# A change to a kernel

A Trainium2 kernel in raw Bass. Each change is traced through the code before it is run; then its result is given, and at the end why.

## The inputs

From the reference program:

~~~python
D_MODEL = 1024
BATCH = 1
SEQ = 512
DEPTH = 2
PLE_DIM = 256
HEAD_DIM = 64
SB_WIDTH = D_MODEL // 4
SB_HEADS = SB_WIDTH // HEAD_DIM
MLA_WIDTH = D_MODEL // 2
MLA_HEADS = MLA_WIDTH // HEAD_DIM
MLA_NOPE_DIM = 64
MLA_ROPE_DIM = 32
MLA_V_DIM = HEAD_DIM
MLA_Q_RANK = 384
MLA_KV_RANK = 256
CONV_WIDTH = D_MODEL // 4
CONV_K = 3
MIX_WIDTH = SB_WIDTH + MLA_WIDTH + CONV_WIDTH
IN_SIZES = (SB_WIDTH, SB_WIDTH, SB_WIDTH,
            MLA_Q_RANK, MLA_KV_RANK, MLA_ROPE_DIM,
            CONV_WIDTH, CONV_WIDTH, CONV_WIDTH)
IN_WIDTH = sum(IN_SIZES)
D_FF = 2816
Q_BLOCK = 128
ROPE_BASE = 10000.0
EPS = 1e-6
NEG_INF = -1e30
N_HEADS_A = 12
N_KV_A = 4
IDX_HEADS = 8
IDX_DIM = 64
IDX_ROPE_DIM = 32
TOPK_MAX = 256
DIL_PATTERNS = ((128, 1), (512, 4), (2048, 16))
HEADS_PER_DIL = 4
N_MEM_HEADS = 4
MEM_TOKENS = 256
D_FF_2 = ((8 * D_MODEL // 3 + 255) // 256) * 256
BLK = 128
ROPE_THETA = 10000.0
NEG = -1e30
A_IN = sum(A_SIZES)
B_IN = sum(B_SIZES)
def setup_inputs(seed=0):
    out = dict(first_inputs(seed))
    for name, value in second_inputs(seed + 1).items():
        if name != "x":
            out[name + "_2"] = value
    return out
def setup_inputs(seed=0):
    import zlib
    import numpy as np
    out = dict(_drawn_inputs(seed))
    spreads = {}
    factors = {'g_mla_q': 6.565,
     'g_mla_kv': 4.512,
     'g_ple_pre': 3.488,
     'l0_norm_mix_2': 7.922,
     'l0_norm_mem_2': 8.0,
     'l0_norm_ffn_2': 7.766,
     'l1_norm_mix_2': 8.0,
     'l1_norm_mem_2': 22.373,
     'l1_norm_ffn_2': 21.551}
    for name, (base, spread) in spreads.items():
        noise = np.random.default_rng([zlib.crc32(name.encode()), seed]).standard_normal(out[name].shape)
        drawn = base * np.exp(spread * noise) if base else spread * noise
        out[name] = __import__('jax').numpy.asarray(drawn.astype(out[name].dtype))
    for name, factor in factors.items():
        out[name] = (out[name] * factor).astype(out[name].dtype)
    return out
~~~

## The kernel

This version passes the check below. Parts that the changes do not touch are left out, as marked.

~~~python
from contextlib import ExitStack, contextmanager
import numpy as np
import concourse.bass as bass
from concourse import mybir
P = 128
D, S, DEPTH = 1024, 512, 2
KD = D // P
QB = S // P
PLE = 256
HD = 64
FF = 2816
KF = FF // P
QR, KVR = 384, 256
KQ, KKV = QR // P, KVR // P
MH, NOPE, ROPE = 8, 64, 32
MQ = NOPE + ROPE
SBH = 4
# ... lines 18 to 24 left out
TAKEN = -3e38
TILES = 8
# ... lines 27 to 30 left out
AHEAD = 8
IN_A, IN_DSA, IN_DIL = 18, 18, 20
# ... lines 33 to 35 left out
V_MQ, V_MKV, V_CONV = 64, 67, 69
# ... lines 37 to 40 left out
C_ID, C_TRI, C_ONEN, C_PMLA, C_PFULL, C_PIDX = range(0, 6 * P, P)
NC_F = 6 * P
M_STRICT, M_BAND, M_CAUSAL, M_DIL16 = 0, P, 2 * P, 3 * P
NM = 4 * P
# ... lines 45 to 64 left out
    def full(self, s, k=1):
        self.items[s.name] = self.items.get(s.name, 0) + k
        return self._value(s) + self.credit.get(s.name, 0)
    def room(self, s, k=1):
        self.items[s.name] = self.items.get(s.name, 0) + k
        return self._value(s)
    def now(self, s):
        return self._value(s) + self.credit.get(s.name, 0)
    @contextmanager
    def loop(self, n):
        self.calls += 1
        key = (str(self.e.engine), self.calls)
        self.e.nop(nofuse=True)
        with self.e.Fori(0, n) as i:
            before = dict(self.items)
            self.loops.append((i, self.trips.get(key, {})))
            yield i
            self.loops.pop()
        per = {s: v - before.get(s, 0) for s, v in self.items.items()}
        self.trips[key] = per
        for s, v in per.items():
            self.items[s] = before.get(s, 0) + n * v
def program(nc, A, trips):
    ctx = ExitStack()
    at = [-(-nc.sbuf_base // 32) * 32]
# ... lines 90 to 94 left out
    def sb(name, shape, dt=F32, offset=None):
        n = int(np.prod(shape[1:])) * (2 if dt == BF16 else 4)
        o = region(-(-n // 32) * 32) if offset is None else offset
        return nc.alloc_sbuf_tensor_at(name, list(shape), dt, offset=o)
    KB = 1024
    X = sb("X", [P, KD, S])
    HHo, HLo = region(16 * KB), region(16 * KB)
    HH = sb("HH", [P, KD, S], F32R, offset=HHo)
    HL = sb("HL", [P, KD, S], F32R, offset=HLo)
    slot_at = [region(8 * KB) for _ in range(RING)]
    RS = sb("RS", [P, S])
    RY = sb("RY", [P, S])
    YSS = sb("YSS", [P, S])
# ... lines 108 to 110 left out
    T = sb("T", [P, 2, S], offset=To)
    MRAW = sb("MRAW", [P, NM], offset=To)
    Yo = region(16 * KB)
    Y = sb("Y", [P, KD, S], offset=Yo)
    GS, US = Y[:, 0:2], Y[:, 2:4]
    cf = sb("cf", [P, NC_F])
    mb = sb("mb", [P, NM], BF16)
# ... lines 118 to 120 left out
    tabM = sb("tabM", [P, 2, S])
# ... lines 122 to 125 left out
    WIT = sb("WIT", [P, QB, IDXH])
# ... lines 127 to 130 left out
    WH = [sb(f"WH{j}", [P, TILES * P], F32R, offset=o + 4 * KB) for j, o in enumerate(slot_at)]
    HIDH = sb("HIDH", [P, KF, S], F32R, offset=ar)
    HIDL = sb("HIDL", [P, KF, S], F32R, offset=ar + KF * 2 * KB)
    PROJ = sb("PROJ", [P, 20, S], offset=ar)
    QM = sb("QM", [P, MH, S], offset=ar + 40 * KB)
# ... lines 136 to 139 left out
    CH = sb("CH", [P, KQ + KKV, S], F32R, offset=ar + 56 * KB)
    CL = sb("CL", [P, KQ + KKV, S], F32R, offset=ar + 66 * KB)
# ... lines 142 to 144 left out
    VT = sb("VT", [P, 3, QB, 4 * HD], offset=ar + 76 * KB)
    VTM = VT[:, 1:3].rearrange("p a b c -> p (a b c)").rearrange("p (b c) -> p b c", b=QB)
    VMEM = {"dsa": sb("VMEMa", [P, MB, 4 * HD], offset=ar + 80 * KB), "dil": sb("VMEMb", [P, MB, 4 * HD], offset=ar + 48 * KB)}
    exch = sb("exch", [P, NE], offset=ar + 44 * KB)
    ST = sb("ST", [P, 2, 2, 4 * QB], offset=ar + 44 * KB + 1088)
    XT = sb("XT", [P, 2, 2, 4 * QB], offset=ar + 44 * KB + 1344)
    XD = sb("XD", [P, 2, 2, 4 * QB], offset=ar + 44 * KB + 1600)
    XM = sb("XM", [P, 2, QB, 2 * 4 * QB], offset=ar + 44 * KB + 1856)
    XN = sb("XN", [P, 2, 4 * QB], offset=ar + 44 * KB + 2880)
    XF = sb("XF", [P, 2, 4 * QB], offset=ar + 44 * KB + 3008)
# ... lines 155 to 165 left out
    PRT = {"mla": sb("PRTa", [P, 4 * S], offset=SQo)}
    PRT["dsa"] = PRT["dil"] = PRT["mem_dsa"] = PRT["mem_dil"] = sb("PRTb", [P, 8 * S], offset=HHo)
    SBE = sb("SBE", [P, 3, S], offset=Yo)
    SBL = sb("SBL", [P, 10 * P], offset=Yo + 6 * KB)
# ... lines 170 to 175 left out
    PA, PB, PC, PD = (ctx.enter_context(nc.psum_tensor(f"ps{x}", [P, 2, S], F32)) for x in "ABCD")
    MS_Y, MS_X = PD[:, 0], PD[:, 1]
    credit = {}
    def sem(name, start=0):
        credit[name] = start
        return ctx.enter_context(nc.semaphore(name))
    landed = [sem(f"w_landed{j}") for j in range(RING + 2)]
    w_hi = sem("w_hi")
    w_split = sem("w_split")
    piece_used = sem("piece_used", AHEAD)
# ... lines 186 to 202 left out
    pj_done = sem("pj_done", 2)
    vt_ready, vt_done = sem("vt_ready"), sem("vt_done", 2)
    z_ready, zl_ready, zsp_ready, e_ready, w_ready = map(sem, ("z_ready", "zl_ready", "zsp_ready", "e_ready", "w_ready"))
    sbo_ready = sem("sbo_ready")
    cv_ready = sem("cv_ready")
# ... lines 208 to 218 stand in the diff
    xm_ready, x_got, x_taken, xd_ready, xe_ready = map(sem, ("xm_ready", "x_got", "x_taken", "xd_ready", "xe_ready"))
    p_in, p_ready = sem("p_in"), sem("p_ready")
# ... lines 221 to 226 left out
    ident, tri, onen = cf[:, C_ID:C_ID + P], cf[:, C_TRI:C_TRI + P], cf[:, C_ONEN:C_ONEN + P]
    W_AT = DEPTH * NV
# ... lines 229 to 242 stand in the diff
                for half in range(2):
                    r = slice(64 * half, 64 * half + 64)
                    kv = 2 * (c // 3) + half
                    n = (b + 1) * P
                    yield 2 * c + half, PROJ[r, c, b * P:(b + 1) * P], \
                        [(PROJ[r, 6 + c // 3, 0:n], SEL[b][:, :], 0, 0, n)], \
# ... lines 249 to 283 left out
    def score_bank(which, i):
        return (PA, PB)[i % 4 // 2][:, i % 2]
# ... lines 286 to 291 left out
    def turned(which, pair, block):
        at = pair % turned_slots(which) * 2 * S + block * P
# ... lines 294 to 299 left out
        return [(g, min(4, blocks - g)) for g in range(0, blocks, 4)]
    def pairs_of(which):
# ... lines 302 to 309 stand in the diff
            return [(PROJ[:, c], P, tabF, C_PFULL) for c in range(8)]
        return [(PROJ[:, 6 * g + c], P, tabF, C_PFULL) for g in range(3) for c in range(4)]
    def v_list(which):
        if which == "sb":
            return [([PROJ[:, C_SV + c, b * P:(b + 1) * P] for b in range(QB)], VT[:, 0, :, c * P:(c + 1) * P]) for c in range(2)]
        if which == "mla":
            return [([PROJ[:, C_SV + c, b * P:(b + 1) * P] for b in range(QB)], VTM[:, :, c * P:(c + 1) * P]) for c in range(4)]
        if which == "dsa":
            return [([PROJ[:, 8 + c, b * P:(b + 1) * P] for b in range(QB)], VT[:, 0, :, c * P:(c + 1) * P]) for c in range(2)]
        if which in ("mem_dsa", "mem_dil"):
            return [([KVM[:, 2 + c, b * P:(b + 1) * P] for b in range(MB)], VMEM[which[4:]][:, :, c * P:(c + 1) * P]) for c in range(2)]
        out = [([PROJ[:, 4 + c, b * P:(b + 1) * P] for b in range(QB)], VT[:, 0, :, c * P:(c + 1) * P]) for c in range(2)]
        for g in (1, 2):
            out += [([PROJ[:, 6 * g + 4 + c, b::QB] for b in range(QB)], VT[:, g, :, c * P:(c + 1) * P]) for c in range(2)]
        return out
# ... lines 325 to 329 left out
    SB_UNITS = [(h, b) for h in range(SBH) for b in reversed(range(QB))]
# ... lines 331 to 335 left out
    def _(sp):
        n = Counts(sp, credit, trips)
        turn = 0
# ... lines 339 to 381 left out
        turn = 0
# ... lines 383 to 388 left out
        def ring(pieces, tiles=TILES):
# ... lines 390 to 393 left out
        def rounds(pieces, tiles=TILES):
# ... lines 395 to 432 left out
    def _(pe):
# ... lines 434 to 440 left out
        def piece(slot, out, hi, lo, tiles, start=True, stop=True, cols=(0, P), first_tile=0, done=piece_used):
            for t in range(tiles):
                w = slice((first_tile + t) * P + cols[0], (first_tile + t) * P + cols[1])
                pe.matmul(out, WH[slot][:, w], hi[:, t], start=start and t == 0, stop=False)
                pe.matmul(out, WL[slot][:, w], hi[:, t], start=False, stop=False)
                mm = pe.matmul(out, WH[slot][:, w], lo[:, t], start=False, stop=stop and t == tiles - 1)
            if done is not None:
                mm.then_inc(done, 1)
# ... lines 449 to 493 left out
        def whole(out, slot=None):
            slot = next_slot() if slot is None else slot
            pe.wait_ge(w_split, n.full(w_split))
            piece(slot, out, HH, HL, KD)
# ... lines 498 to 536 left out
        def embed():
            pe.wait_ge(p_ready, n.full(p_ready, 2))
            for m in range(KD):
                if m % 4 == 0:
                    slot = next_slot()
# ... lines 542 to 546 left out
        def output_room(normed):
            if normed:
                pe.wait_ge(out_free, n.room(out_free))
            else:
                pe.wait_ge(x_ready, n.full(x_ready) - 2)
        def mean_square_y():
# ... lines 553 to 555 left out
            pe.matmul(MS_Y, onen, SQ[:, 1], start=False, stop=True).then_inc(ms_ready, 1)
        def squares(k, width=S, out=MS_X, some=None):
            for i in some or range(k):
                pe.wait_ge(sq_ready, n.full(sq_ready))
                pe.matmul(out[:, 0:width], onen, SQ[:, i % 2, 0:width],
                          start=i == 0, stop=i == k - 1).then_inc(sq_used, 1)
        def project_mix():
            first_four([mix_bank(p) for p in range(4)])
            whole(mix_bank(4), RING)
# ... lines 565 to 574 stand in the diff
            pe.wait_ge(em_done, n.now(em_done))
            for g in range(2, KD):
                if g >= 4:
                    pe.wait_ge(pj_done, n.now(pj_done) + g - 1)
# ... lines 579 to 587 stand in the diff
            pe.wait_ge(vt_done, n.room(vt_done))
# ... lines 589 to 603 stand in the diff
                h, b = SB_UNITS[u]
                pe.wait_ge(zsp_ready, n.full(zsp_ready))
                for k in range(b, QB):
                    o = sb_bank(b)[:, (k - b) * P:]
                    mm = pe.matmul(o, tri if k == b else onen, SBL[:, sb_at(k):sb_at(k) + sb_w(k)], start=False,
                                   stop=k == QB - 1, skip_group_check=True)
                mm.then_inc(e_ready, 1)
            def pv(h):
                pe.wait_ge(w_ready, w_base + QB * (h + 1))
                for b in range(QB):
                    o = PD[64 * (h % 2):64 * (h % 2) + 64, h // 2, b * P:S]
# ... lines 615 to 642 stand in the diff
            pe.wait_ge(pt_done, n.now(pt_done))
            rotate(rope_list(which))
        def rotate(ropes):
            for v, (src, rows, tab, perm) in enumerate(ropes):
                pe.wait_ge(rot_done, n.room(rot_done))
                pe.matmul(PC[0:rows, v % 2], cf[0:rows, perm:perm + rows], src[0:rows], start=True, stop=True).then_inc(rot_ready, 1)
        def dil_scores():
            pe.wait_ge(rot_done, n.now(rot_done))
            pe.wait_ge(pj_done, n.now(pj_done))
            base = n.now(p_exp)
            tokens = v_list("mem_dil") + v_list("dil")
            for j, (c, b) in enumerate(DIL_PAIRS):
# ... lines 655 to 665 left out
                for x in range(2):
                    pe.matmul(dil_bank(j, x)[:, dil_first(b):2 * P], identb[:], mb[:, M_BAND + dil_first(b):M_CAUSAL + P],
                              start=False, stop=True, skip_group_check=True)
                    mm = pe.matmul(dil_bank(j, x)[:, 2 * P:S], identb[:], mb[:, M_CAUSAL:M_DIL16 + P],
# ... lines 670 to 673 left out
        def dil_exchange():
            pe.wait_ge(xm_ready, n.full(xm_ready))
            for layout, at in ((0, E_TO_STEP), (1, E_TO_BLOCK)):
                mm = pe.matmul(MS_X[:, layout * P:(layout + 1) * P], exch[:, at:at + P], XM[:, layout].rearrange("p r n -> p (r n)"),
                               start=layout == 0, stop=layout == 1, skip_group_check=True)
            mm.then_inc(x_got, 1)
        def dil_weigh():
            base, out_base = n.now(pt_done), n.now(ol_ready)
            turns, weighed = 0, 0
            for j in range(len(DIL_PAIRS) + 2):
# ... lines 684 to 692 left out
                if j >= 2:
                    c, b = DIL_PAIRS[j - 2]
                    blocks = dil_turns(j - 2)
                    if j == 2:
                        pe.wait_ge(ol_ready, out_base)
                    weighed += len(groups(len(blocks)))
                    pe.wait_ge(pt_done, base + weighed)
                    for i in sorted(range(len(blocks)), key=lambda i: (blocks[i][1], blocks[i][0])):
                        x, k = blocks[i]
                        v, cols = dil_values(c, b, x, k)
                        at = dil_turned_at(j - 2, i)
                        mm = pe.matmul(PD[64 * x:64 * x + 64, c, cols], v, PRT["dil"][:, at:at + P], start=b == 0 and k == 1,
                                       stop=b == QB - 1 and k == 3, skip_group_check=True)
                    mm.then_inc(pv_done, 1)
            n.room(pt_done, turns)
            n.full(ol_ready, 2)
        def attend(which):
            pairs = pairs_of(which)
# ... lines 711 to 717 stand in the diff
                if j >= ahead or which == "mem_dil":
                    pe.wait_ge(p_exp, exp_base + 2 * (j - ahead) + 2)
                last = len(pairs[j][0][2]) - 1
# ... lines 721 to 728 stand in the diff
                        if mask is not None:
                            mm = pe.matmul(score_bank(which, 2 * j + x)[:, at_mask:at_mask + mask.shape[-1]], identb[:], mask,
                                           start=False, stop=True, skip_group_check=True)
                mm.then_inc(s_ready, 1)
            def turn_pair(j):
# ... lines 734 to 736 left out
                for g, m in groups(len(blocks)):
                    pe.wait_ge(pt_done, n.room(pt_done))
                    for b in range(m):
                        t = pe.transpose(PC[:, turns % 2, b * P:(b + 1) * P], blocks[g + b], ident)
                    t.then_inc(pt_ready, 1)
# ... lines 742 to 747 stand in the diff
                pe.wait_ge(pt_done, turned_base + weighed)
                blocks = len(pairs[j][0][3])
                for b in range(blocks):
                    for x, (h, q, segs, values, cols) in enumerate(pairs[j]):
                        o = PD[64 * x:64 * x + 64, (h // 2) % 2, cols]
                        mm = pe.matmul(o, values[b], turned(which, j, x * blocks + b), start=b == 0, stop=b == blocks - 1,
                                       skip_group_check=True)
                mm.then_inc(pv_done, 1)
# ... lines 756 to 768 left out
        def out_projection(which, normed=True):
# ... lines 770 to 780 left out
        def next_piece(p, between=None):
            pe.wait_ge(pj_done, n.room(pj_done))
            pe.wait_ge(w_split, n.full(w_split))
            slot = next_slot()
# ... lines 785 to 788 left out
        def project_dsa():
# ... lines 790 to 810 left out
            ropes = rope_list("idx")
# ... lines 812 to 826 left out
        def project_dil():
# ... lines 828 to 831 left out
            ropes = rope_list("dil")
# ... lines 833 to 839 left out
        def memory_heads():
            pe.wait_ge(ch_ready, n.full(ch_ready, KD))
            pe.wait_ge(cl_ready, n.full(cl_ready, KD))
            for c in range(4):
                pe.wait_ge(pj_done, n.room(pj_done))
                pe.wait_ge(w_split, n.full(w_split))
                piece(next_slot(), PA[:, c % 2, 0:MEM], NH, NL, KD)
        pe.wait_ge(cf_in, 16)
        with n.loop(DEPTH):
# ... lines 849 to 862 stand in the diff
            n.full(x_ready, 2 * KD)
            project_gates()
# ... lines 865 to 896 left out
    def _(act):
# ... lines 898 to 913 left out
        def rstd(src, out, size, ready, extra=0.0, w=S):
# ... lines 915 to 942 left out
        def squares(chunks, bank, size, out, extra=0.0, w=S):
            for k, c in enumerate(chunks):
                act.wait_ge(sq_used, n.room(sq_used))
                act.activation(SQ[:, k % 2, 0:w], c, ACT.Square).then_inc(sq_ready, 1)
            act.wait_ge(sq_used, n.now(sq_used))
            rstd(bank, out, size, rc_ready, extra, w)
# ... lines 949 to 995 left out
        def to_tokens(which):
            for v, tokens in enumerate(v_list(which)):
                to_token(tokens, v)
# ... lines 999 to 1018 left out
        def dil_weigh():
            used_base, turns = n.now(pv_done), 0
            for j in range(len(DIL_PAIRS) + 2):
                if j < len(DIL_PAIRS):
                    if j >= 4:
                        act.wait_ge(pv_done, used_base + j - 3)
                    for g, m in groups(len(dil_turns(j))):
                        at = dil_turned_at(j, g)
# ... lines 1027 to 1034 left out
        def stick_breaking():
# ... lines 1036 to 1050 left out
                    act.wait_ge(sbo_ready, n.full(sbo_ready))
                act.activation(SBW[:, sb_at(b):sb_at(b) + sb_w(b)], sb_bank(b), ACT.Exp).then_inc(w_ready, 1)
            sp_base = n.now(zsp_ready)
# ... lines 1054 to 1061 stand in the diff
                act.activation(HH[:, c], PD[:, c], ACT.Copy).then_inc(oh_ready, 1)
        def attend(which):
            pairs = pairs_of(which)
# ... lines 1065 to 1073 left out
            def copy_turned(j):
# ... lines 1075 to 1078 left out
                for g, m in groups(pair_blocks(pairs[j])):
                    at = j % slots * 2 * S + g * P
                    act.wait_ge(pt_ready, n.full(pt_ready))
                    act.activation(PRT[which][:, at:at + m * P], PC[:, turns % 2, 0:m * P], ACT.Copy).then_inc(pt_done, 1)
                    turns += 1
            for j in range(len(pairs) + late + 1):
# ... lines 1085 to 1090 left out
                if j - late > 0 and (j - late) % 4 == 0:
                    c = (j - late - 1) // 4
                    act.wait_ge(pv_done, used_base + j - late)
                    act.activation(OH[which][:, O_AT[which] + c], PD[:, c % 2], ACT.Copy).then_inc(oh_ready, 1)
# ... lines 1095 to 1098 left out
        with n.loop(DEPTH) as layer:
            act.wait_ge(vec_ok, n.full(vec_ok))
# ... lines 1101 to 1118 stand in the diff
            ffn(layer=layer)
            residual(lambda k: v_col(V_PRE_PLE + k), embedding=True)
            n.full(piece_used, KD)
            tables_for(ACT.Sigmoid)
            for m in range(KD):
                act.wait_ge(pj_done, n.full(pj_done))
                act.nop(nofuse=True)
                act.activation(T[:, m % 2], T[:, m % 2], ACT.Sigmoid).then_inc(sg_ready, 1)
# ... lines 1127 to 1132 left out
        for kind in ("dsa", "dil"):
# ... lines 1134 to 1143 left out
            if kind == "dsa":
                act.wait_ge(vt_ready, n.full(vt_ready))
                act.activation(WIT[:], PC[:, 0].rearrange("p (b c) -> p b c", c=P)[:, :, 0:IDXH],
                               ACT.Copy, scale=float(IDXH ** -0.5 * HD ** -0.5)).then_inc(vt_done, 1)
                for i, (b, h) in enumerate(LOGITS):
                    w = (b + 1) * P
                    act.wait_ge(lg_ready, n.full(lg_ready))
                    act.wait_ge(lr_used, n.room(lr_used))
                    act.activation(T[:, i % 2, 0:w], PB[:, i % 2, 0:w], ACT.Relu).then_inc(lr_ready, 1)
# ... lines 1153 to 1161 left out
            n.full(piece_used, KD if kind == "dsa" else KD // 2)
            pre_norm(lambda k: w_col((W_FFN0 if kind == "dsa" else W_FFN1) + k))
            ffn(False)
            pre_norm((lambda k: w_col(W_MIX1 + k)) if kind == "dsa" else None)
# ... lines 1166 to 1172 stand in the diff
        def step(ins):
            ins.then_inc(dve_step, 1)
            dve.wait_ge(dve_step, n.full(dve_step))
        def low_part(k, gain):
            dve.wait_ge(hh_ready, n.full(hh_ready))
            dve.scalar_tensor_tensor(out=HL[:, k], in0=X[:, k], scalar=gain(k), in1=HH[:, k],
                                     op0=ALU.mult, op1=ALU.subtract).then_inc(hl_ready, 1)
            n.full(hl_ready)
        def residual(post, gain):
            dve.wait_ge(ry_ready, n.full(ry_ready))
            for k in range(KD):
                if k > 0:
                    dve.wait_ge(x_ready, n.now(x_ready))
                dve.scalar_tensor_tensor(out=MS_X, in0=Y[:, k], scalar=v_col(post + k), in1=MS_Y,
                                         op0=ALU.mult, op1=ALU.mult).then_inc(dve_step, 1)
# ... lines 1188 to 1200 left out
        def plain_residual(per, gain):
            def sum_square(k):
# ... lines 1203 to 1207 left out
                ins = dve.tensor_tensor(Y[:, 0], Y[:, 0], Y[:, k], ALU.add)
# ... lines 1209 to 1231 left out
        def ffn(normed=True, embedding=False):
# ... lines 1233 to 1250 left out
            if embedding:
                dve.wait_ge(p_ready, n.full(p_ready))
                dve.tensor_tensor(PL[:], PRAW[:], PH[:], ALU.subtract).then_inc(p_ready, 1)
# ... lines 1254 to 1260 left out
        def outputs(tabs=()):
# ... lines 1262 to 1264 left out
                    angle(inv, tab, (m - 1) % 2)
                add_squares(m)
# ... lines 1267 to 1284 stand in the diff
                dve.wait_ge(zl_ready, n.full(zl_ready))
                if u >= QB and u % QB == 0:
# ... lines 1287 to 1304 stand in the diff
        def low_of(src, c, which="mla"):
            dve.wait_ge(oh_ready, n.full(oh_ready))
            dve.tensor_tensor(OL[which][:, c], src, OH[which][:, c], ALU.subtract).then_inc(ol_ready, 1)
        def convolution_step(c, k):
            b, g, h = PROJ[:, C_CONV + c], PROJ[:, C_CONV + 2 + c], PROJ[:, C_CONV + 4 + c]
            y = T[:, c]
            tap = lambda k: v_col(V_CONV + 2 * k + c)
            if k > 0:
                dve.wait_ge(dve_step, n.now(dve_step))
            if k == 0:
                ins = dve.tensor_tensor(g, g, h, ALU.mult)
            elif k == 1:
                ins = dve.tensor_scalar(y, g, tap(2), None, ALU.mult)
            elif k == 2:
                ins = dve.scalar_tensor_tensor(out=y[:, 1:], in0=g[:, :S - 1], scalar=tap(1), in1=y[:, 1:], op0=ALU.mult, op1=ALU.add)
            elif k == 3:
                ins = dve.scalar_tensor_tensor(out=y[:, 2:], in0=g[:, :S - 2], scalar=tap(0), in1=y[:, 2:], op0=ALU.mult, op1=ALU.add)
            else:
                dve.tensor_tensor(y, y, b, ALU.mult).then_inc(cv_ready, 1)
# ... lines 1324 to 1352 stand in the diff
            done = 0
            def some_of_selection():
                nonlocal done
                if done < half_rounds:
                    half_round(2 * TOPK // 8 - half_rounds + done)
                    done += 1
            def peak(j):
                at = 2 * j % 8
# ... lines 1361 to 1364 left out
            def normalize(j):
                at = 2 * j % 8
# ... lines 1367 to 1498 left out
        for ins in (dve.memset(lnsc[:], float(np.log(MQ ** -0.5))),
                    dve.tensor_copy(mb[:], MRAW[:]), dve.tensor_copy(identb[:], ident)):
            ins.then_inc(dve_step, 1)
            n.full(dve_step)
        dve.wait_ge(dve_step, n.now(dve_step))
        with n.loop(DEPTH) as layer:
            dve.wait_ge(hl_ready, n.now(hl_ready))
            dve.nop(nofuse=True)
            dve.tensor_scalar(VL[:, 0:16], VALL[:, bass.ds(layer * NV, 16)], 0.5, None, ALU.mult)
            dve.tensor_scalar(VL[:, 16:], VALL[:, bass.ds(layer * NV + 16, NV - 16)], 1.0, None, ALU.mult).then_inc(vec_ok, 1)
            dve.wait_ge(vec_ok, n.full(vec_ok))
            ffn()
            dve.wait_ge(tab_ok, n.full(tab_ok, 2))
# ... lines 1512 to 1521 stand in the diff
            residual(V_POST_MIX, lambda k: v_col(V_PRE2 + k))
            ffn(embedding=True)
            n.full(tab_ok, 4)
            residual(V_POST2, lambda k: v_col(V_PRE_PLE + k))
            n.full(piece_used, 2)
# ... lines 1527 to 1529 left out
            for m in range(KD):
                dve.wait_ge(piece_used, n.full(piece_used))
                dve.nop(nofuse=True)
                dve.tensor_tensor(T[:, m % 2], PC[:, m] if m < 2 else PA[:, m % 2], RS[:], ALU.mult).then_inc(pj_done, 1)
# ... lines 1534 to 1538 left out
                dve.tensor_tensor(Y[:, m], T[:, m % 2], PROJ[:, m], ALU.mult).then_inc(yb_ready, 1)
            n.full(ysq_ready)
            residual(V_POST_PLE, lambda k: v_col(V_NEXT + k))
        for kind in ("dsa", "dil"):
            dve.wait_ge(rs_ready, n.full(rs_ready))
            if kind == "dsa":
# ... lines 1545 to 1547 left out
                ropes = rope_list("idx")
# ... lines 1549 to 1571 left out
            else:
# ... lines 1573 to 1575 left out
                ropes = rope_list("dil")
# ... lines 1577 to 1591 left out
        for k in range(KD):
            dve.scalar_tensor_tensor(out=Y[:, k], in0=X[:, k], scalar=w_col(W_FINAL + k), in1=RS[:],
                                     op0=ALU.mult, op1=ALU.mult).then_inc(yb_ready, 1)
def constants():
    cf = np.zeros((P, NC_F), np.float32)
    k = np.arange(P)
    cf[k, C_ID + k] = 1
# ... lines 1599 to 1605 stand in the diff
                cf[s + half + i, c + s + i] = -1
                cf[s + i, c + s + half + i] = 1
                inv[s + i, col] = inv[s + half + i, col] = f[i]
    m = np.zeros((P, NM), np.float32)
    exch = np.zeros((P, NE), np.float32)
    q, key = k[:, None], k[None, :]
# ... lines 1612 to 1620 left out
def tiles(w, m, width=P):
    return w[:, m * P:m * P + width].reshape(-1, P, width).transpose(1, 0, 2)
def weight_stream(a):
    out = np.zeros((PIECES, P, TILES, P), np.float32)
    at = 0
    def put(*parts):
        nonlocal at
        t = 0
        for w in parts:
            out[at, :, t:t + w.shape[1], :w.shape[2]] = w
            t += w.shape[1]
        at += 1
    def ffn(gate, up, down):
# ... lines 1634 to 1636 left out
        for m in range(KD):
            t = tiles(down, m)
            for q in range(3):
                put(t[:, 8 * q:8 * q + DOWN[q]])
    for l in range(DEPTH):
        ffn(a["w1_gate"][l], a["w1_up"][l], a["w1_down"][l])
# ... lines 1643 to 1662 stand in the diff
        for m in range(0, KD, 4):
            put(*[tiles(a["w_ple_proj"][l], m + i) for i in range(4)])
        for m in range(KD):
            put(tiles(a["w_ple_gate"][l], m))
    order = [(2 * (c // 3) + half) * 3 + c % 3 for c in range(6) for half in range(2)]
    cols = np.concatenate([np.arange(h * HD, (h + 1) * HD) for h in order])
# ... lines 1669 to 1698 left out
def vectors(a, inv):
    cols = lambda g: np.asarray(g).reshape(-1, P).T
# ... lines 1701 to 1711 left out
    cf, inv, masks, exch = constants()
# ... lines 1713 to 1726 left out
    for _ in range(2):
# ... lines 1728 to 1732 left out
~~~

## The check

Each version is built for the chip and then run in the instruction-level simulator with its race detector on. The run must end, and the outputs must be finite and agree with the reference within bounds. A version can fail by a data race, a semaphore race, a deadlock, NaN or inf, wrong values, a read of memory that it has not written, or a refusal by the build. The simulator fills memory that was never written with NaN and refuses most reads of bytes that still belong to an earlier tile.

## Change 1, to the kernel above

~~~diff
--- before.py
+++ after.py
@@ -208,11 +208,10 @@
     oh_ready, ol_ready = sem("oh_ready"), sem("ol_ready")
     ch_ready, cl_ready = sem("ch_ready"), sem("cl_ready")
     rc_ready = sem("rc_ready")
-    mla_done = sem("mla_done", 1)
+    mla_done = sem("mla_done")
     rot_ready, rot_done = sem("rot_ready"), sem("rot_done", 2)
     s_ready, nm_ready, p_exp, p_norm, pt_ready, pv_done = map(sem, ("s_ready", "nm_ready", "p_exp", "p_norm", "pt_ready", "pv_done"))
     pt_done = sem("pt_done", 2)
-    key_shared = sem("key_shared")
     part_done = sem("part_done")
     lg_ready, lr_ready, lr_used = sem("lg_ready"), sem("lr_ready"), sem("lr_used", 2)
     sel_ready = sem("sel_ready")
@@ -229,14 +228,17 @@
     w_col = lambda c: VALL[:, W_AT + c:W_AT + c + 1]
     v_col = lambda c: VL[:, c:c + 1]
     C_CONV, C_SQ, C_SK, C_SV, C_CQ, C_KR = 0, 8, 10, 12, 14, 19
+    MIX_CHUNKS = [C_CQ + i for i in range(6)] + [C_CONV + i for i in range(6)] + [C_SV, C_SV + 1, C_SQ, C_SK, C_SQ + 1, C_SK + 1]
+    SB_V_AT, TURNED_AT = 15, 9
     def mla_rows():
         for c in range(MH // 2):
             for b in range(QB):
-                for h in (2 * c, 2 * c + 1):
-                    n = (b + 1) * P
-                    q = QM[0:MQ, h, b * P:(b + 1) * P]
-                    yield h, q, [(PROJ[0:MQ, h, 0:n], mb[:, M_CAUSAL:M_CAUSAL + P], b * P, 0, n)], \
-                        [VTM[:, j, h * HD:(h + 1) * HD] for j in range(b + 1)], slice(b * P, (b + 1) * P)
+                for half in range(2):
+                    h, n, cols = 2 * c + half, (b + 1) * P, slice(b * P, (b + 1) * P)
+                    r, t = slice(64 * half, 64 * half + 64), slice(32 * (h % 4), 32 * (h % 4) + 32)
+                    yield h, None, [(QM[r, c, cols], PROJ[r, c, 0:n], None, 0, 0, n),
+                                    (QM[t, 4 + h // 4, cols], PROJ[t, C_KR, 0:n], mb[:, M_CAUSAL:M_CAUSAL + P], b * P, 0, n)], \
+                        [VTM[:, j, h * HD:(h + 1) * HD] for j in range(b + 1)], cols
     def dsa_rows():
         for c in range(6):
             for b in range(QB):
@@ -302,8 +304,8 @@
         rows = RAN[which]()
         return [rows[i:i + 2] for i in range(0, len(rows), 2)]
     def rope_list(which):
-        if which == "mla":
-            return [(PROJ[:, C_KR], P, tabM, C_PMLA)] + [(QM[:, h], MQ, tabM, C_PMLA) for h in range(MH)]
+        if which == "key":
+            return [(PROJ[:, C_KR], P, tabM, C_PMLA)]
         if which == "idx":
             return [(PROJ[:, c], P, tabI, C_PIDX) for c in range(10, 15)]
         if which == "dsa":
@@ -565,10 +567,17 @@
             mean_square_x()
             whole(mix_bank(5), RING + 1)
             n.room(pj_done, 6)
-            with n.loop((IN_A - 6) // 4):
-                for p in range(4):
-                    pe.wait_ge(pj_done, n.room(pj_done))
-                    whole(PA[:, p % 2])
+            for p in range(6, IN_A):
+                pe.wait_ge(pj_done, n.room(pj_done))
+                whole(PA[:, p % 2])
+                if p == 7:
+                    squares(KQ, out=MS_Y)
+                if p == 8:
+                    squares(KKV, out=MS_X)
+                    rotate(rope_list("key"))
+                if p == SB_V_AT:
+                    pe.wait_ge(rot_done, n.now(rot_done))
+                    to_tokens("sb")
         def project_gates():
             first_pair((PC[:, 0], PC[:, 1]))
             mean_square_x()
@@ -579,9 +588,10 @@
                 whole(PA[:, g % 2], RING + g - 2 if g < 4 else None)
             n.room(pj_done, KD)
         def to_tokens(which):
-            pe.wait_ge(pj_done, n.now(pj_done))
-            pe.wait_ge(rot_done, n.now(rot_done))
-            pe.wait_ge(pt_done, n.now(pt_done))
+            if which != "sb":
+                pe.wait_ge(pj_done, n.now(pj_done))
+                pe.wait_ge(rot_done, n.now(rot_done))
+                pe.wait_ge(pt_done, n.now(pt_done))
             for v, tokens in enumerate(v_list(which)):
                 to_token(tokens, v)
         def to_token(tokens, v):
@@ -589,15 +599,16 @@
             for b, s in enumerate(tokens[0]):
                 t = pe.transpose(PC[:, v % 2, b * P:(b + 1) * P], s, ident)
             t.then_inc(vt_ready, 1)
-        def latent_norm():
-            squares(KQ, out=PB[:, 0])
-            squares(KKV, out=PB[:, 1])
         def stick_breaking_and_latent_heads():
             def z(u):
                 h, b = SB_UNITS[u]
                 r = slice(64 * (h % 2), 64 * (h % 2) + 64)
                 if u >= QB:
                     pe.wait_ge(w_ready, w_base + u - QB + 1)
+                elif u == 0:
+                    pe.wait_ge(pj_done, n.now(pj_done) - 2)
+                elif u == 2:
+                    pe.wait_ge(pj_done, n.now(pj_done))
                 pe.matmul(sb_bank(b), PROJ[r, C_SK + h // 2, b * P:(b + 1) * P], PROJ[r, C_SQ + h // 2, b * P:S], start=True, stop=False)
                 pe.matmul(sb_bank(b)[:, 0:P], identb[:], mb[:, M_STRICT:M_STRICT + P], start=False, stop=True).then_inc(z_ready, 1)
             def r(u):
@@ -615,28 +626,48 @@
                     mm = pe.matmul(o, VT[:, 0, b, h * HD:(h + 1) * HD], SBW[:, sb_at(b):sb_at(b) + sb_w(b)],
                                    start=b == 0, stop=b == QB - 1, skip_group_check=True)
                 mm.then_inc(sbo_ready, 1)
-            def latent_head(m):
+            def latent_pieces(m):
                 if m == 0:
                     pe.wait_ge(ch_ready, n.full(ch_ready, KQ + KKV))
                     pe.wait_ge(cl_ready, n.full(cl_ready, KQ + KKV))
-                pe.wait_ge(mla_done, n.room(mla_done))
+                if m > 0 and m % 2 == 0:
+                    pe.wait_ge(mla_done, n.full(mla_done))
+                else:
+                    pe.wait_ge(rot_done, n.now(rot_done))
+                    pe.wait_ge(vt_done, n.now(vt_done))
                 pe.wait_ge(w_split, n.full(w_split))
                 slot = next_slot()
-                piece(slot, PC[0:MQ, 0], CH, CL, KQ, cols=(0, MQ), done=None)
-                piece(slot, PC[:, 1], CH[:, KQ:], CL[:, KQ:], KKV, first_tile=KQ)
+                if m % 2 == 1:
+                    piece(slot, PC[:, 0], CH, CL, KQ, done=None)
+                    piece(slot, PC[:, 1], CH[:, KQ:], CL[:, KQ:], KKV, first_tile=KQ)
+                else:
+                    turned_queries = m // 2 < 2
+                    piece(slot, PC[:, 0], CH[:, KQ:], CL[:, KQ:], KKV, done=None if turned_queries else piece_used)
+                    if turned_queries:
+                        piece(slot, PC[:, 1], CH, CL, KQ, first_tile=KKV)
+            def turn_latents(c):
+                pe.wait_ge(mla_done, n.full(mla_done))
+                if c < 2:
+                    n.room(rot_done)
+                    pe.matmul(PC[:, 1], cf[:, C_PMLA:C_PMLA + P], QM[:, 4 + c], start=True, stop=True).then_inc(rot_ready, 1)
+                n.room(vt_done)
+                for b, src in enumerate(v_list("mla")[c][0]):
+                    t = pe.transpose(PC[:, 0, b * P:(b + 1) * P], src, ident)
+                t.then_inc(vt_ready, 1)
             w_base = n.now(w_ready)
-            pe.wait_ge(rc_ready, n.full(rc_ready, 2))
-            pe.wait_ge(vt_done, n.now(vt_done))
             for u in range(len(SB_UNITS) + LATE):
                 if u < len(SB_UNITS):
                     z(u)
                 if u % 2 == 1 and u // 2 < MH:
-                    latent_head(u // 2)
+                    latent_pieces(u // 2)
                 if u >= LATE:
                     r(u - LATE)
+                if u % 4 == 2 and u < 16:
+                    turn_latents(u // 4)
                 if u >= LATE + 1 and (u - LATE) % QB == 0:
                     pv((u - LATE) // QB - 1)
             pv(SBH - 1)
+            pe.wait_ge(mla_done, n.full(mla_done))
             n.full(w_ready, len(SB_UNITS))
         def turn(which):
             pe.wait_ge(vt_done, n.now(vt_done))
@@ -711,7 +742,6 @@
             ahead, late = ahead_of(which)
             pe.wait_ge(rot_done, n.now(rot_done))
             pe.wait_ge(vt_done, n.now(vt_done))
-            pe.wait_ge(ol_ready, n.now(ol_ready))
             exp_base, out_base, turned_base = n.now(p_exp), n.now(ol_ready), n.now(pt_done)
             turns, weighed = 0, 0
             def scores(j):
@@ -721,8 +751,8 @@
                 for s in range(last + 1):
                     for x, (h, q, segs, values, cols) in enumerate(pairs[j]):
                         qa, key, mask, at_mask, at_key, w = (q, *segs[s]) if q is not None else segs[s]
-                        mm = pe.matmul(score_bank(which, 2 * j + x)[:, at_key:at_key + w], qa, key, start=at_key % S == 0,
-                                       stop=mask is None, skip_group_check=True)
+                        mm = pe.matmul(score_bank(which, 2 * j + x)[:, at_key:at_key + w], qa, key, start=s == 0,
+                                       stop=s == last and mask is None, skip_group_check=True)
                 for x, (h, q, segs, values, cols) in enumerate(pairs[j]):
                     for seg in segs:
                         mask, at_mask = seg[-4], seg[-3]
@@ -742,6 +772,8 @@
                     turns += 1
             def weigh(j):
                 nonlocal weighed
+                if j == 0:
+                    pe.wait_ge(ol_ready, out_base)
                 if j % 4 == 0 and j >= 8:
                     pe.wait_ge(ol_ready, out_base + j // 4 - 1)
                 weighed += len(groups(pair_blocks(pairs[j])))
@@ -849,14 +881,8 @@
             ffn()
             n.full(x_ready, KD)
             project_mix()
-            to_tokens("sb")
-            latent_norm()
             stick_breaking_and_latent_heads()
             n.full(ol_ready, 4)
-            pe.wait_ge(mla_done, n.now(mla_done))
-            turn("mla")
-            to_tokens("mla")
-            pe.wait_ge(key_shared, n.full(key_shared))
             attend("mla")
             out_projection("mla")
             ffn(embedding=True)
@@ -1054,8 +1080,16 @@
             for u in range(len(SB_UNITS) + LATE):
                 if u < len(SB_UNITS):
                     log1p(u)
+                if u == 2:
+                    act.wait_ge(pj_done, n.now(pj_done))
+                    for c in range(2):
+                        act.wait_ge(cv_ready, n.full(cv_ready))
+                        act.activation(HH[:, 6 + c], T[:, c], ACT.Copy).then_inc(oh_ready, 1)
                 if u >= LATE:
                     weight(u - LATE)
+                if u % 4 == 2 and u < 16:
+                    act.wait_ge(vt_ready, n.full(vt_ready))
+                    act.activation(v_list("mla")[u // 4][1], PC[:, 0].rearrange("p (b c) -> p b c", c=P), ACT.Copy).then_inc(vt_done, 1)
             n.full(zsp_ready, len(SB_UNITS))
             act.wait_ge(sbo_ready, n.full(sbo_ready))
             for c in range(2):
@@ -1101,18 +1135,15 @@
             ffn()
             residual(lambda k: v_col(V_PRE_MIX + k))
             n.full(piece_used, IN_A)
-            act.wait_ge(pj_done, n.full(pj_done, IN_A))
-            to_tokens("sb")
-            squares([PROJ[:, C_CQ + c] for c in range(KQ)], PB[:, 0], QR, RY, extra=1.0)
-            squares([PROJ[:, C_CQ + KQ + c] for c in range(KKV)], PB[:, 1], KVR, YSS)
+            act.wait_ge(pj_done, n.full(pj_done, 6))
+            squares([PROJ[:, C_CQ + c] for c in range(KQ)], MS_Y, QR, RY, extra=1.0)
+            squares([PROJ[:, C_CQ + KQ + c] for c in range(KKV)], MS_X, KVR, YSS)
             for c in range(KQ + KKV):
                 act.activation(CH[:, c], PROJ[:, C_CQ + c], ACT.Copy, scale=v_col(V_MQ + c)).then_inc(ch_ready, 1)
-            for c in range(2):
-                act.wait_ge(cv_ready, n.full(cv_ready))
-                act.activation(HH[:, 6 + c], T[:, c], ACT.Copy).then_inc(oh_ready, 1)
+            to_tokens("sb")
+            n.full(pj_done, IN_A - 6)
             stick_breaking()
             n.full(piece_used, MH)
-            to_tokens("mla")
             attend("mla")
             outputs(1)
             residual(lambda k: v_col(V_PRE2 + k))
@@ -1166,7 +1197,7 @@
     @block.vector
     def _(dve):
         n = Counts(dve, credit, trips)
-        for s in (pj_done, mla_done, rot_done, lr_used):
+        for s in (pj_done, rot_done, lr_used):
             dve.sem_inc(s, credit[s.name])
         dve.sem_inc(sq_used, 2)
         dve.sem_inc(pt_done, 2)
@@ -1267,18 +1298,24 @@
             n.full(ysq_ready)
         def project_mix():
             def chunk(p):
-                c = C_CONV + p if p < 6 else C_SQ + p - 6
+                c = MIX_CHUNKS[p]
                 dve.wait_ge(piece_used, n.full(piece_used))
                 dve.scalar_tensor_tensor(out=PROJ[:, c], in0=mix_bank(p), scalar=HD ** -0.5 if C_SQ <= c < C_SK else 1.0, in1=RS[:],
                                          op0=ALU.mult, op1=ALU.mult).then_inc(pj_done, 1)
                 n.full(pj_done)
-            for p in range(6):
+            step_at = 0
+            for p in range(IN_A):
                 chunk(p)
-            dve.wait_ge(pj_done, n.now(pj_done))
-            for p in range(6, IN_A):
-                chunk(p)
-                if p < 16:
-                    convolution_step((p - 6) // 5, (p - 6) % 5)
+                if p == TURNED_AT:
+                    turn(rope_list("key"))
+                if p >= 10 and p - 10 < KQ + KKV:
+                    latent_low(p - 10)
+                if p == 12:
+                    dve.wait_ge(pj_done, n.now(pj_done))
+                if p >= 12:
+                    for _ in range(1 if p < 14 else 2):
+                        convolution_step(step_at // 5, step_at % 5)
+                        step_at += 1
         def stick_breaking_and_latent_heads():
             def softplus(u):
                 h, b = SB_UNITS[u]
@@ -1287,18 +1324,31 @@
                     dve.wait_ge(e_ready, e_base + u)
                 dve.scalar_tensor_tensor(out=SBL[:, sb_at(b):sb_at(b) + sb_w(b)], in0=sb_bank(b), scalar=0.0,
                                          in1=SBE[:, u % 3, 0:sb_w(b)], op0=ALU.max, op1=ALU.add).then_inc(zsp_ready, 1)
-            def latent_head(m):
+            def latent_pieces(m):
+                c = m // 2
+                if m == 0:
+                    dve.wait_ge(rc_ready, n.full(rc_ready, 2))
                 dve.wait_ge(piece_used, n.full(piece_used))
-                dve.tensor_tensor(QM[0:MQ, m], PC[0:MQ, 0], RY[0:MQ], ALU.mult)
-                dve.tensor_tensor(PROJ[0:NOPE, m], PC[0:NOPE, 1], YSS[0:NOPE], ALU.mult)
-                dve.tensor_tensor(PROJ[64 * (m % 2):64 * (m % 2) + HD, C_SV + m // 2], PC[NOPE:P, 1], YSS[NOPE:P],
-                                  ALU.mult).then_inc(mla_done, 1)
+                if m % 2 == 1:
+                    dve.tensor_tensor(QM[:, c], PC[:, 0], RY[:], ALU.mult)
+                    ins = dve.tensor_tensor(PROJ[:, c], PC[:, 1], YSS[:], ALU.mult)
+                else:
+                    if c < 2:
+                        dve.tensor_tensor(QM[:, 4 + c], PC[:, 1], RY[:], ALU.mult)
+                    ins = dve.tensor_tensor(PROJ[:, C_SV + c], PC[:, 0], YSS[:], ALU.mult)
+                ins.then_inc(mla_done, 1)
                 n.full(mla_done)
             e_base = n.now(e_ready)
-            for u in range(len(SB_UNITS)):
-                softplus(u)
+            for u in range(len(SB_UNITS) + 1):
+                if u in (2, 6):
+                    turn([(QM[:, 4 + u // 4], P, tabM, C_PMLA)], 1)
+                if u < len(SB_UNITS):
+                    softplus(u)
+                if u == 2:
+                    for c in range(2):
+                        low_of(T[:, c], 6 + c)
                 if u % 2 == 1:
-                    latent_head(u // 2)
+                    latent_pieces(u // 2)
             n.full(e_ready, len(SB_UNITS))
             for c in range(2):
                 low_of(PD[:, c], c)
@@ -1324,29 +1374,19 @@
                 return
             ins.then_inc(dve_step, 1)
             n.full(dve_step)
-        def turn(ropes):
+        def turn(ropes, bank=None):
             for v, (src, rows, tab, perm) in enumerate(ropes):
                 dve.wait_ge(rot_ready, n.full(rot_ready))
-                j = v % 2
+                j = v % 2 if bank is None else bank
                 dve.tensor_tensor(PC[0:rows, j], PC[0:rows, j], tab[0:rows, 1], ALU.mult).then_inc(dve_step, 1)
                 n.full(dve_step)
                 step(dve.tensor_tensor(src[0:rows], src[0:rows], tab[0:rows, 0], ALU.mult))
                 dve.tensor_tensor(src[0:rows], src[0:rows], PC[0:rows, j], ALU.add).then_inc(rot_done, 1)
                 n.full(rot_done)
-        def latent_norm():
-            dve.wait_ge(rc_ready, n.full(rc_ready, 2))
-            for c in range(KQ + KKV):
-                dve.wait_ge(ch_ready, n.full(ch_ready))
-                dve.scalar_tensor_tensor(out=CL[:, c], in0=PROJ[:, C_CQ + c], scalar=v_col(V_MQ + c), in1=CH[:, c],
-                                         op0=ALU.mult, op1=ALU.subtract).then_inc(cl_ready, 1)
-            for c in range(2):
-                low_of(T[:, c], 6 + c)
-        def share_key():
-            dve.wait_ge(rot_done, n.now(rot_done))
-            dve.wait_ge(mla_done, n.now(mla_done))
-            for h in range(MH):
-                ins = dve.tensor_copy(PROJ[NOPE:MQ, h], PROJ[NOPE:MQ, C_KR])
-            ins.then_inc(key_shared, 1)
+        def latent_low(c):
+            dve.wait_ge(ch_ready, n.full(ch_ready))
+            dve.scalar_tensor_tensor(out=CL[:, c], in0=PROJ[:, C_CQ + c], scalar=v_col(V_MQ + c), in1=CH[:, c],
+                                     op0=ALU.mult, op1=ALU.subtract).then_inc(cl_ready, 1)
         def attend(which, half_rounds=0):
             pairs = pairs_of(which)
             ahead, late = ahead_of(which)
@@ -1512,10 +1552,7 @@
             residual(V_POST1, lambda k: v_col(V_PRE_MIX + k))
             dve.wait_ge(rs_ready, n.full(rs_ready))
             project_mix()
-            latent_norm()
             stick_breaking_and_latent_heads()
-            turn(rope_list("mla"))
-            share_key()
             attend("mla")
             n.full(piece_used, KD)
             outputs()
@@ -1599,7 +1636,7 @@
     cf[:, C_TRI:C_TRI + P] = -(k[:, None] >= k[None, :]).astype(np.float32)
     cf[:, C_ONEN:C_ONEN + P] = -1
     inv = np.zeros((P, 3), np.float32)
-    for col, (c, starts, half) in enumerate(((C_PMLA, (NOPE,), ROPE // 2), (C_PFULL, (0, 64), HD // 2), (C_PIDX, (0, 64), 16))):
+    for col, (c, starts, half) in enumerate(((C_PMLA, (0, 32, 64, 96), ROPE // 2), (C_PFULL, (0, 64), HD // 2), (C_PIDX, (0, 64), 16))):
         f = (np.float32(BASE) ** (-np.arange(half, dtype=np.float32) / np.float32(half))).astype(np.float32)
         for s in starts:
             for i in range(half):
@@ -1643,20 +1680,20 @@
         w = a["w_in"][l]
         kv = 768 + QR + KVR
         cv = kv + ROPE
+        for m in range(5):
+            put(tiles(w[:, 768:], m))
+        put(tiles(np.tile(w[:, kv:cv], (1, P // ROPE)), 0))
         for m in range(6):
             put(tiles(w[:, cv:], m))
-        for m in range(6):
+        for m in (4, 5, 0, 2, 1, 3):
             put(tiles(w, m))
-        for m in range(5):
-            put(tiles(w[:, 768:], m))
-        t = np.zeros((P, TILES, P), np.float32)
-        t[:, :, NOPE:MQ] = tiles(w[:, kv:], 0, ROPE)
-        put(t)
-        uq, ukv = a["w_mla_uq"][l], a["w_mla_ukv"][l]
-        for h in range(MH):
-            q = np.zeros((P, KQ, P), np.float32)
-            q[:, :, :MQ] = uq[:, h * MQ:(h + 1) * MQ].reshape(KQ, P, MQ).transpose(1, 0, 2)
-            put(q, tiles(ukv, h))
+        uq, ukv = a["w_mla_uq"][l].reshape(QR, MH, MQ), a["w_mla_ukv"][l].reshape(KVR, MH, NOPE + HD)
+        heads = lambda w, at, some: tiles(w[:, some, at].reshape(w.shape[0], P), 0)
+        for c in range(MH // 2):
+            pair, four = slice(2 * c, 2 * c + 2), slice(4 * c, 4 * c + 4)
+            value = heads(ukv, slice(NOPE, NOPE + HD), pair)
+            put(*([value, heads(uq, slice(NOPE, MQ), four)] if c < 2 else [value]))
+            put(heads(uq, slice(0, NOPE), pair), heads(ukv, slice(0, NOPE), pair))
         for m in range(KD):
             put(tiles(a["w_out"][l], m))
         ffn(a["w2_gate"][l], a["w2_up"][l], a["w2_down"][l])
~~~

### Trace

1. The hunks in order.
- `mla_done` loses its credit and `key_shared` goes.
- `MIX_CHUNKS` is added. `mla_rows` yields two segments, reading QM, PROJ and KR.
- `rope_list("key")` replaces the mla list.
- PE `project_mix` is unrolled, with squares into MS_Y and MS_X, the key rotation and the sb transposes inside it.
- `to_tokens` is guarded.
- `latent_head` becomes `latent_pieces` plus `turn_latents` on PC.
- Attend loses an `ol_ready` wait, gains one at `weigh(0)`, and gets new start/stop flags.
- ACT moves its convolution copies and value evacuations into `stick_breaking`.
- DVE gets a new chunk order, `latent_low` and `turn(..., bank)`.
- The constants rotate at four starts, and the weight stream is reordered.

2. Do the weights match the chunks? `MIX_CHUNKS` is 14..19, 0..5, 12, 13, 8, 10, 9, 11. The host puts five latent tiles, the key tiled four times, six conv tiles, then (4,5,0,2,1,3): v0, v1, q0, k0, q1, k1. They match. Pieces stay 26 (6+6+6+8). Even m with c<2 puts 2 value tiles then 3 query tiles, read with `first_tile=KKV`; odd m puts 3 then 2, read with `first_tile=KQ`. Each m gives exactly one `piece_used`.

3. Project trips on PE. `wait_ge(pj_done, n.room(pj_done))` at p asks for p+1 with credit 2, so p-1 chunks are done. At p=7 chunks 0..5 are done, so ACT's wait for six can be met and the squares proceed. At p=8 KR (chunk 5) is ready for the rotation. At p=15 chunks 0..13 are done, so SV at positions 12 and 13 is written before the transposes; `rot_done` frees PC first. MS_Y and MS_X were last read before DVE's chunks began. `mix_bank` is not printed, but six finished chunks release all its early banks.

4. DVE in the same phase. `turn` at p=9 needs PE's p=8 only. `latent_low` at p=10..14 needs `ch_ready`, which follows the ACT norms fed by PE p=7 and 8; nothing there waits on DVE's chunk 10. Convolution steps: 1+1+2*4 = 10, all of them. The wait at p=12 covers chunks 6..11, and each k>0 waits on `dve_step`. Closed.

5. Is z issued before its operands or over a live bank? u=0 waits for 16 chunks, which includes 14 (SQ) and 15 (SK), the head 0 operands. Chunks 16 and 17 sit in PA. `sb_bank` is left out; u=0 and u=1 are b=3 and b=2, and u=2 waits for all chunks. With PC and PD otherwise in use, the printed lines show no conflict.

6. `mla_done` by hand. DVE adds 8. PE `n.full` calls: turn 0 gets 1, pieces 2 gets 2, turn 1 gets 3, pieces 4 gets 4, turn 2 gets 5, pieces 6 gets 6, turn 3 gets 7, the end gets 8. Each equals the m+1 whose PC data must be consumed. `rot_done` is 3 per layer on both sides (1 key, 2 queries). `vt_done` is 6 per layer (2 sb, 4 latent), and ACT waits for six `vt_ready`.

7. PC reuse. After turn 0, PC0 holds the transposes for ACT and PC1 the rotation for DVE. Pieces 1 waits `rot_done` and `vt_done`, so both are free. Pieces 2 follows `mla_done` 2. DVE `turn` with bank 1 matches PE's `PC[:, 1]`, and u=2 and 6 select QM 4 and 5. The source written by DVE is ordered through `mla_done`, PE and `rot_ready`.

8. Is there a cycle at u=6? Turn 1 needs DVE pieces 2, after softplus 4 and 5. The printed `e_ready` wait at u=4 asks for r(3). z(6) needs w unit 2, so LATE is at most 3, and r(3) is issued at u=6 or earlier, before `turn_latents(1)` in the same trip. ACT has done log1p(5) by then, and its `vt_ready` wait comes after weight(3). At u=10 r(7) likewise precedes turn 2, and at u=14 r(11) precedes turn 3. At u=2 ACT's wait on `cv_ready` concerns work DVE finished in project. No cycle.

9. Removed waits. PE dropped `rc_ready`, but pv writes PD, which ACT's rstd read. DVE waits `rc_ready` before pieces 0, PE waits `mla_done` in turn 0 before any pv, so that read is ordered. `vt_done` before pv is covered by pieces 0. HH[6+c] is written by ACT only after all 18 chunks, so PE has finished HH. DVE's HL[6+c] follows all `piece_used`.

10. The values. PROJ 14 and 15 are overwritten by latent values only after `ch_ready` and `cl_ready` were met. PROJ 0..3 are overwritten after the convolution in DVE order. KR holds four copies, and the rotation and tabM now act on four 32-row groups, so QM[t] and KR[t] agree for h%4. RY scales both query parts, YSS the key nope part.

11. Attend entry. Scores may start before `ol_ready`, writing PA and PB; pv(3) has waited for all `w_ready`. In the mla call PD is written only in `weigh`, which now waits `out_base`. The transposes use PC after `mla_done` 8 and `vt_done`.

12. Scores: two segments at `at_key` 0 with start at s=0 and no stop until the mask. This accumulates correctly, and the mask follows the second segment. The softmax width lines are left out. The Trainium skill's tensor-engine tiling and PSUM pages warn that writes from different row tiles into one bank may collide: h=1 has nope on rows 64..127 and rope on 32..63 in one bank. Between them stands rope h0 on rows 0..31, which must follow nope h0 on the same rows, issued just before nope h1. That is perhaps only partial cover on silicon; matmuls start and complete in program order, but that alone does not order different row tiles of one tiling mode in one bank and quadrant.

13. Weighing. The counts, banks and values close. The riskiest new access is PC reuse by `latent_pieces`, closed by `pe.wait_ge(vt_done, n.now(vt_done))` and the `rot_done` wait beside it. What remains is the row-tile pair in step 12 and the unseen width lines. The forecast is a pass.

Verdict before the run: it passes the check (chance of passing: 75 in 100).

### Result

The version passed the check. It also gave the right result on a Trainium2 chip.

## Why change 1 passed

A near version failed with a data race:

~~~text
PsumBankConflict: PSUM bank conflict (core 0): PE WRITE(psC) and the earlier Activation READ(psC) both use PSUM bank 4, partitions 0-31, and nothing orders them: the earlier instruction is Activation instruction #123 and engine PE is only synchronized with Activation instructions through #122.
Prior Instruction I-10864 : ACT Activation wait:S[vt_ready]>=R[Activation_tmp_10686] out=[dt.float32@VT_106_set:[[3072, 128], [256, 4], [1, 128]]] in=[dt.float32@psC_set:[[1024, 128], [1, 512]], 0, 1, 0] func=ActivationFunctionType.Copy  update:S[vt_done]++1
[cut]
~~~

From that version to this one:

~~~diff
--- before.py
+++ after.py
@@ -631,5 +631,5 @@
                     pe.wait_ge(ch_ready, n.full(ch_ready, KQ + KKV))
                     pe.wait_ge(cl_ready, n.full(cl_ready, KQ + KKV))
-                elif m % 2 == 0:
+                if m > 0 and m % 2 == 0:
                     pe.wait_ge(mla_done, n.full(mla_done))
                 else:
~~~

The easiest place to break is the first latent piece. At p == `SB_V_AT`, PE transposes the stick-breaking values into PC[:, 0] and PC[:, 1]. ACT copies them out only after its CH copies. At m = 0 PE writes PC[:, 0] and PC[:, 1] again. The change removed the `pe.wait_ge(vt_done, n.now(vt_done))` that stood before the u loop, so `latent_pieces(0)` needs its own. It has one because `if m > 0 and m % 2 == 0:` sends m = 0 to the `else`, where `pe.wait_ge(vt_done, n.now(vt_done))` waits for both copies.

The near version had `elif m % 2 == 0:` there. m = 0 took the first branch, which waits only `ch_ready` and `cl_ready`, and skipped the `else`. The message shows ACT #123 reading 512 columns of psC into VT with steps 3072 and 256, which is the `VT[:, 0]` layout, and adding to `vt_done`. PE knew ACT only through #122, likely the last CH copy. The PE write is likely the m = 0 value piece into PC[:, 0]; the message does not name it.

The rule comes from the message and the PSUM page: two engines on one bank and quadrant need an order. `ch_ready` does not cover a later ACT instruction.

The trace in hindsight. The forecast was right. Step 13 decided it, naming PC reuse and the `vt_done` wait; step 9 ("covered by pieces 0") placed that wait at m = 0. Step 7 began at "After turn 0" and never walked the m = 0 branch against the two stick-breaking copies, so the tightest case was closed only in passing.

Recounted: 26 pieces, 10 convolution steps, `mla_done` 1 to 8, `rot_done` 3 and `vt_done` 6 per layer, `LATE` at most 3.

Steps 3 and 5 rested on the unprinted `mix_bank` and `sb_bank`, step 12 on unprinted width lines. The simulator pass settles these for the checker. The correct chip result shows no harm from step 12's row-tile pair in that run, without proving it safe in general.

To carry over. When a wait before a loop is moved into branches inside it, walk the first trip through the exact `if`/`elif`/`else` and confirm that it waits for the last reader of the PSUM bank it overwrites. A semaphore raised by earlier instructions of that reader's engine does not cover the read.
